# A change to a kernel

A Trainium2 kernel in Tile. Each change is traced through the code before it is run; then its result is given, and at the end why.

## The inputs

From the reference program:

~~~python
D_MODEL = 2048
BATCH = 1
SEQ = 256
DEPTH = 1
ATT_HEAD_DIM = 64
ATT_Q_HEADS = 16
ATT_KV_HEADS = 4
ATT_GROUP = ATT_Q_HEADS // ATT_KV_HEADS
WINDOW = 128
ATT_BLOCK = WINDOW
ATT_WIDTH = ATT_Q_HEADS * ATT_HEAD_DIM
KV_WIDTH = ATT_KV_HEADS * ATT_HEAD_DIM
POOL_WINDOWS = (2, 4, 8, 16)
POOL_GROUPS = len(POOL_WINDOWS)
POOL_WIDTH = D_MODEL // 2
POOL_GROUP_DIM = POOL_WIDTH // POOL_GROUPS
D_INNER = D_MODEL
SSM_HEAD_DIM = 64
SSM_HEADS = D_INNER // SSM_HEAD_DIM
SSM_GROUPS = 4
HEADS_PER_GROUP = SSM_HEADS // SSM_GROUPS
D_STATE = 128
CONV_K = 4
CHUNK = 128
CONV_CH = D_INNER + 2 * SSM_GROUPS * D_STATE
N_BRANCH = 3
D_FF = -(-8 * D_MODEL // (3 * 256)) * 256
EPS = 1e-6
IN_WIDTHS = (ATT_WIDTH, KV_WIDTH, KV_WIDTH, POOL_WIDTH, D_INNER, CONV_CH, SSM_HEADS, N_BRANCH * D_MODEL)
IN_COLS = sum(IN_WIDTHS)
kernel_name = 'hybrid_gated_swa_pool_ssd_block'
_drawn_inputs = setup_inputs
def setup_inputs(seed: int = 0) -> dict:
    key = jax.random.key(seed)
    ks = jax.random.split(key, 24)
    f32 = jnp.float32
    def nrm(k, shape, scale):
        return jax.random.normal(k, shape, f32) * scale
    dt0 = jnp.exp(jax.random.uniform(ks[6], (DEPTH, SSM_HEADS), f32, np.log(1e-3), np.log(1e-1)))
    dt_bias = dt0 + jnp.log(-jnp.expm1(-dt0))
    a_log = jnp.log(jax.random.uniform(ks[7], (DEPTH, SSM_HEADS), f32, 1.0, 16.0))
    return {
        'x': nrm(ks[0], (BATCH, SEQ, D_MODEL), 1.0),
        'ln1_w': 1.0 + nrm(ks[1], (DEPTH, D_MODEL), 0.05),
        'w_in': nrm(ks[2], (DEPTH, D_MODEL, IN_COLS), D_MODEL ** -0.5),
        'attn_sink': nrm(ks[3], (DEPTH, ATT_Q_HEADS), 0.5),
        'conv_w': nrm(ks[4], (DEPTH, CONV_K, CONV_CH), CONV_K ** -0.5),
        'conv_b': nrm(ks[5], (DEPTH, CONV_CH), 0.02),
        'dt_bias': dt_bias,
        'a_log': a_log,
        'd_skip': 1.0 + nrm(ks[8], (DEPTH, SSM_HEADS), 0.1),
        'ssm_norm_w': 1.0 + nrm(ks[9], (DEPTH, D_INNER), 0.05),
        'pool_w': nrm(ks[10], (DEPTH, POOL_GROUPS, POOL_GROUP_DIM, POOL_GROUP_DIM), POOL_GROUP_DIM ** -0.5),
        'pool_scale': 1.0 + nrm(ks[11], (DEPTH, POOL_WIDTH), 0.1),
        'w_attn_br': nrm(ks[12], (DEPTH, ATT_WIDTH, D_MODEL), ATT_WIDTH ** -0.5),
        'w_pool_br': nrm(ks[13], (DEPTH, POOL_WIDTH, D_MODEL), POOL_WIDTH ** -0.5),
        'w_ssm_br': nrm(ks[14], (DEPTH, D_INNER, D_MODEL), D_INNER ** -0.5),
        'w_out': nrm(ks[15], (DEPTH, D_MODEL, D_MODEL), D_MODEL ** -0.5),
        'ln2_w': 1.0 + nrm(ks[16], (DEPTH, D_MODEL), 0.05),
        'w_gate_up': nrm(ks[17], (DEPTH, D_MODEL, 2 * D_FF), D_MODEL ** -0.5),
        'w_down': nrm(ks[18], (DEPTH, D_FF, D_MODEL), D_FF ** -0.5),
        'final_w': 1.0 + nrm(ks[19], (D_MODEL,), 0.05),
    }
def setup_inputs(seed=0):
    import zlib
    import numpy as np
    out = dict(_drawn_inputs(seed))
    spreads = {}
    factors = {'attn_sink': 8.0, 'conv_b': 4.188}
    for name, (base, spread) in spreads.items():
        noise = np.random.default_rng([zlib.crc32(name.encode()), seed]).standard_normal(out[name].shape)
        drawn = base * np.exp(spread * noise) if base else spread * noise
        out[name] = __import__('jax').numpy.asarray(drawn.astype(out[name].dtype))
    for name, factor in factors.items():
        out[name] = (out[name] * factor).astype(out[name].dtype)
    return out
~~~

## The kernel

This version passes the check below.

~~~python
from collections import deque
from contextlib import ExitStack
import numpy as np
import concourse.bass as bass
import concourse.tile as tile
from concourse import mybir
from concourse._compat import with_exitstack
F32 = mybir.dt.float32
F32R = mybir.dt.float32r
AF = mybir.ActivationFunctionType
ALU = mybir.AluOpType
AX = mybir.AxisListType
P = 128
D = 2048
SEQ = 256
T = SEQ // P
EPS = 1e-6
KD = D // P
HD = 64
KVH = 4
QG = 4
C_Q = 0
C_K = 1024
C_V = 1280
C_U = 1536
C_Z = 2560
C_XBC = 4608
C_DT = 7680
C_G = 7712
NB = 512
POOL_WINDOWS = (2, 4, 8, 16)
PADW = 16
SSM_HEADS = 32
GROUPS = 4
HPG = 8
DFF = 5632
FB = DFF // NB
FF_PARTS = (range(0, 4), range(4, 8), range(8, FB))
NEG = -1e30
K_LE = 0
K_GT = 128
K_MC = 256
K_MP = 384
K_IV = 512
K_N = K_IV + 4 * PADW
def constants():
    c = np.zeros((P, K_N), np.float32)
    r = np.arange(P)
    c[:, K_LE:K_LE + P] = r[:, None] <= r[None, :]
    c[:, K_GT:K_GT + P] = r[:, None] > r[None, :]
    c[:, K_MC:K_MC + P] = np.where(r[None, :] > r[:, None], 0.0, NEG)
    c[:, K_MP:K_MP + P] = np.where(r[None, :] <= r[:, None], 0.0, NEG)
    for g, w in enumerate(POOL_WINDOWS):
        n = np.minimum(np.arange(PADW) + 1, w).astype(np.float32)
        c[:, K_IV + g * PADW:K_IV + (g + 1) * PADW] = np.float32(1.0) / n
    return np.concatenate([np.eye(P, dtype=np.float32), c], axis=1)
@with_exitstack
def hybrid_block(ctx: ExitStack, tc: tile.TileContext, ins, out):
    nc = tc.nc
    pe, dve, act, pool, sp = nc.tensor, nc.vector, nc.scalar, nc.gpsimd, nc.sync
    const = ctx.enter_context(tc.tile_pool(name="const", bufs=1))
    wpool = ctx.enter_context(tc.tile_pool(name="wpool", bufs=1))
    work = ctx.enter_context(tc.tile_pool(name="work", bufs=1))
    small = ctx.enter_context(tc.tile_pool(name="small", bufs=1))
    ps_acc = ctx.enter_context(tc.tile_pool(name="ps_acc", bufs=4, space=bass.MemoryType.PSUM))
    ps_tr = ctx.enter_context(tc.tile_pool(name="ps_tr", bufs=2, space=bass.MemoryType.PSUM))
    ps_sm = ctx.enter_context(tc.tile_pool(name="ps_sm", bufs=2, space=bass.MemoryType.PSUM))
    def k4(shape, dt=F32, name="k4"):
        return work.tile([P, *shape], dt, tag="k4", name=name, bufs=25)
    def k2(shape, dt=F32, name="k2", tag="k2", bufs=6):
        return work.tile([P, *shape], dt, tag=tag, name=name, bufs=bufs)
    def k1(shape, dt=F32, name="k1", tag="k1", bufs=6):
        return work.tile([P, *shape], dt, tag=tag, name=name, bufs=bufs)
    def tiny(shape, name, bufs=2):
        return small.tile([P, *shape], F32, tag=name, name=name, bufs=bufs)
    def acc():
        return ps_acc.tile([P, NB], F32, tag="acc", name="acc")
    def tr():
        return ps_tr.tile([P, NB], F32, tag="tr", name="tr")
    def sm():
        return ps_sm.tile([P, NB], F32, tag="sm", name="sm")
    def bc(ap, shape):
        while ap.ndim < len(shape):
            ap = ap.unsqueeze(ap.ndim)
        return ap.broadcast_to(shape)
    tasks = deque()
    def side(n=1):
        for _ in range(min(n, len(tasks))):
            tasks.popleft()()
    def split(src, hi, lo, scale=None):
        if scale is None:
            act.copy(hi, src)
            dve.tensor_tensor(lo, src, hi.bitcast(F32), ALU.subtract)
        else:
            act.activation(hi, src, AF.Copy, scale=scale)
            dve.scalar_tensor_tensor(lo, src, scale, hi.bitcast(F32), ALU.mult, ALU.subtract)
    def weights(loads, shape):
        raw = wpool.tile([P, *shape], F32, tag="raw", name="raw", bufs=3)
        for to, src in loads:
            sp.dma_start(to(raw), src)
        n, cols = shape
        parts = []
        for h in range(2):
            a, b = h * (n // 2), (h + 1) * (n // 2)
            hi = wpool.tile([P, b - a, cols], F32R, tag="whi", name="whi", bufs=4)
            lo = wpool.tile([P, b - a, cols], F32R, tag="wlo", name="wlo", bufs=4)
            split(raw[:, a:b], hi, lo)
            parts.append((a, b, hi, lo))
        return parts
    def rows(w, k0, n, c0, cols):
        return w[k0 * P:(k0 + n) * P, c0:c0 + cols].rearrange("(k p) c -> p k c", p=P)
    class Parts:
        def __init__(self, n, name):
            self.t = [
                (k4([4, SEQ], F32R, f"{name}_hi"), k4([4, SEQ], F32R, f"{name}_lo")) for _ in range(n // 4)
            ]
        def hi(self, k):
            return self.t[k // 4][0][:, k % 4, :]
        def lo(self, k):
            return self.t[k // 4][1][:, k % 4, :]
        def two(self, k):
            hi, lo = self.t[k // 4]
            return hi[:, k % 4:k % 4 + 2, :], lo[:, k % 4:k % 4 + 2, :]
    def three(o, xh, xl, yh, yl, first, last):
        pe.matmul(o, lhsT=xh, rhs=yh, start=first, stop=False)
        pe.matmul(o, lhsT=xh, rhs=yl, start=False, stop=False)
        pe.matmul(o, lhsT=xl, rhs=yh, start=False, stop=last)
    def tokens_block(a, nk, loads_of, cols, before=None):
        accs = [acc() for _ in range(T)]
        step = 8 if cols <= 256 else 4
        for i in range(0, nk, step):
            n = min(step, nk - i)
            if before is not None:
                before(i)
            for s, e, hi, lo in weights(loads_of(i, n), [n, cols]):
                for t in range(T):
                    tok = slice(t * P, (t + 1) * P)
                    for j in range(e - s):
                        k = i + s + j
                        three(
                            accs[t][:, :cols], a.hi(k)[:, tok], a.lo(k)[:, tok], hi[:, j, :], lo[:, j, :],
                            k == 0, k == nk - 1,
                        )
                side()
        return accs
    def plain_loads(w, k0, c0, cols):
        return lambda i, n: [(lambda r: r[:, :, :], rows(w, k0 + i, n, c0, cols))]
    def channels_block(a, loads_of):
        accs = [acc() for _ in range(2)]
        for i in range(0, KD, 8):
            for s, e, hi, lo in weights(loads_of(i), [8, 256]):
                for j in range(e - s):
                    k = i + s + j
                    for c in range(2):
                        wh, wl = hi[:, j, c * P:(c + 1) * P], lo[:, j, c * P:(c + 1) * P]
                        three(accs[c][:, :SEQ], wh, wl, a.hi(k), a.lo(k), k == 0, k == KD - 1)
                side()
        return accs
    def plain_loads_c(w, c0):
        return lambda i: [(lambda r: r[:, :, :], rows(w, i, 8, c0, 256))]
    w_in = ins["w_in"][0]
    x_in = ins["x"][0].rearrange("(t p) c -> p t c", p=P)
    ones = const.tile([P, P], F32, name="ones")
    pool.memset(ones, 1.0)
    warm = sm()
    for _ in range(9):
        pe.matmul(warm[:, :P], lhsT=ones, rhs=ones, start=True, stop=True)
    ident = const.tile([P, P], F32, name="ident")
    cst = const.tile([P, K_N], F32, name="cst")
    xs4 = [k4([T, NB], F32, "x") for _ in range(4)]
    vec = k2([2, P], F32, name="vec")
    r0 = 0
    VEC = {}
    for name, n in (("ln2_w", 16), ("ssm_norm_w", 16), ("pool_scale", 8), ("conv_b", 24)):
        VEC[name] = r0, n
        r0 += n
    n_vec = r0
    def vec_load(name):
        a, n = VEC[name]
        pool.dma_start(vec[a:a + n, 0, :], ins[name][0].rearrange("(a c) -> a c", c=P))
    act.dma_start(ident, ins["cst"][:, :P])
    ln1 = k2([P], F32, "ln1")
    sp.dma_start(ln1[:KD, :], ins["ln1_w"][0].rearrange("(a c) -> a c", c=P))
    sp.dma_start(xs4[0], x_in[:, :, 0:NB])
    act.activation(tiny([1], "junk1"), ones[:, :1], AF.Square)
    vecs = const.tile([P, n_vec + 96], F32, name="vecs")
    vt = sm()
    ln1c = const.tile([P, KD], F32, name="ln1c")
    pe.transpose(vt[:, :KD], ln1[:KD, :], ident[:KD, :KD])
    dve.tensor_copy(ln1c, vt[:, :KD])
    def vcol(name, i):
        return vecs[:, VEC[name][0] + i:VEC[name][0] + i + 1]
    def convw(tap, i):
        c = n_vec + tap * 24 + i
        return vecs[:, c:c + 1]
    def rsqrt(ss, n, shape, name, more=EPS):
        v = tiny(shape, f"{name}_v", 1)
        r = tiny(shape, f"{name}_r", 1)
        q = tiny(shape, f"{name}_q", 1)
        dve.tensor_scalar(v, ss, 1.0 / n, more, ALU.mult, ALU.add)
        act.activation(r, v, AF.Sqrt)
        dve.reciprocal(r, r)
        dve.tensor_tensor(q, r, r, ALU.mult)
        dve.tensor_tensor(q, q, v, ALU.mult)
        dve.tensor_scalar(q, q, -0.5, 1.5, ALU.mult, ALU.add)
        dve.tensor_tensor(r, r, q, ALU.mult)
        return r
    def transposed(block, k0, dst, scale=None):
        for kk in range(0, 4, 2):
            p = tr().rearrange("p (k s) -> p k s", k=2)
            for k in range(2):
                for t in range(T):
                    pe.transpose(
                        p[:, k, t * P:(t + 1) * P], block[:, t, (kk + k) * P:(kk + k + 1) * P], ident
                    )
            if scale is None:
                hi, lo = dst.two(k0 + kk)
                split(p, hi, lo)
            else:
                for k in range(2):
                    kt = k0 + kk + k
                    split(p[:, k, :], dst.hi(kt), dst.lo(kt), scale(kt))
    def turn(block, k0, dst, scale=None):
        tt = k4([4, SEQ], F32, "tt")
        src = block.rearrange("p t (k j c) -> p t k j c", k=4, j=4)
        to = tt.rearrange("p k (t i s) -> p t k i s", t=T, i=4)
        def squares(rows_):
            for i in rows_:
                for j in range(4):
                    dve.transpose(to[32 * j:32 * j + 32, :, :, i, :], src[32 * i:32 * i + 32, :, :, j, :])
        def parts():
            if scale is None:
                hi, lo = dst.t[k0 // 4]
                split(tt, hi, lo)
            else:
                for k in range(4):
                    split(tt[:, k, :], dst.hi(k0 + k), dst.lo(k0 + k), scale(k0 + k))
        return [lambda: squares((0, 1)), lambda: squares((2, 3)), parts]
    h = Parts(KD, "h")
    ss1 = tiny([T, 4], "ss1", 1)
    def h_chunk(j):
        if j < 3:
            sp.dma_start(xs4[j + 1], x_in[:, :, (j + 1) * NB:(j + 2) * NB])
        transposed(xs4[j], 4 * j, h, lambda k: ln1c[:, k:k + 1])
        for t in range(T):
            junk = k2([NB], F32, "junk")
            if t:
                act.activation(junk, xs4[j][:, t, :], AF.Square, accum_out=ss1[:, t, j:j + 1])
            else:
                dve.scalar_tensor_tensor(
                    junk, xs4[j][:, t, :], 1.0, xs4[j][:, t, :], ALU.mult, ALU.mult, accum_out=ss1[:, t, j:j + 1]
                )
    le = cst[:, K_LE:K_LE + P]
    heads = const.tile([P, 3, SSM_HEADS], F32, name="heads")
    sink = const.tile([P, 16], F32, name="sink")
    nsink = const.tile([P, 16], F32, name="nsink")
    gt_r = const.tile([P, P], F32R, name="gt_r")
    rst = const.tile([P, SEQ], F32, name="rst")
    for name in ("ln2_w", "ssm_norm_w", "pool_scale", "conv_b"):
        vec_load(name)
    pool.dma_start(vec[:96, 1, :], ins["conv_w"][0].rearrange("k (a c) -> (k a) c", c=P))
    for i, name in enumerate(("dt_bias", "a_log", "d_skip")):
        pool.dma_start(heads[:, i, :], ins[name][0].partition_broadcast(P))
    pool.dma_start(sink, ins["attn_sink"][0].partition_broadcast(P))
    pool.dma_start(cst, ins["cst"][:, P:])
    def vdt_loads(i, n):
        return [
            (lambda r: r[:, :, 0:256], rows(w_in, i, n, C_V, 256)),
            (lambda r: r[:, :, 256:288], rows(w_in, i, n, C_DT, 32)),
        ]
    vdt = tokens_block(h, KD, vdt_loads, 288, lambda i: h_chunk(i // 4))
    ssum1 = tiny([T], "ssum1", 1)
    dve.tensor_reduce(ssum1, ss1, AX.X, ALU.add)
    rstd1 = rsqrt(ssum1, D, [T], "rs1")
    diag = k2([T, P], F32, "diag")
    for t in range(T):
        dve.tensor_scalar(diag[:, t, :], ident, rstd1[:, t:t + 1], None, ALU.mult)
    rp = sm()
    pe.matmul(rp[:, :SEQ], lhsT=ones, rhs=diag.rearrange("p a b -> p (a b)"), start=True, stop=True)
    dve.tensor_copy(rst, rp[:, :SEQ])
    v = work.tile([P, T, 256], F32, tag="v", name="v", bufs=1)
    dt_in = tiny([T, SSM_HEADS], "dt_in", 1)
    for t, a in enumerate(vdt):
        act.mul(v[:, t, :], a[:, 0:256], rstd1[:, t:t + 1])
        dve.scalar_tensor_tensor(
            dt_in[:, t, :], a[:, 256:288], rstd1[:, t:t + 1], heads[:, 0, :], ALU.mult, ALU.add
        )
    hs = [T, SSM_HEADS]
    dt = tiny(hs, "dt", 1)
    dta = tiny(hs, "dta", 1)
    dta_hi = small.tile([P, *hs], F32R, tag="dta_hi", name="dta_hi", bufs=1)
    dta_lo = tiny(hs, "dta_lo", 1)
    dec = tiny([2, SSM_HEADS], "dec", 1)
    def times():
        e_ = tiny(hs, "sp_e", 1)
        s_ = tiny(hs, "sp_s", 1)
        s2 = tiny(hs, "sp_s2", 1)
        pl = tiny(hs, "sp_p", 1)
        dve.scalar_tensor_tensor(e_, dt_in, -1.0, dt_in, ALU.mult, ALU.min)
        first = act.activation(e_, e_, AF.Exp)
        with tc.issue_after(first.ins):
            ea = const.tile([P, SSM_HEADS], F32, name="ea")
            act.activation(ea, heads[:, 1, :], AF.Exp)
        dve.tensor_scalar(s_, e_, 2.0, None, ALU.add)
        dve.reciprocal(s_, s_)
        dve.tensor_tensor(s_, s_, e_, ALU.mult)
        dve.tensor_tensor(s2, s_, s_, ALU.mult)
        top = 19
        dve.tensor_scalar(pl, s2, 2.0 / top, 2.0 / (top - 2), ALU.mult, ALU.add)
        for m in range(top - 4, 0, -2):
            dve.tensor_tensor(pl, pl, s2, ALU.mult)
            dve.tensor_scalar(pl, pl, 2.0 / m, None, ALU.add)
        dve.tensor_tensor(pl, pl, s_, ALU.mult)
        done = dve.scalar_tensor_tensor(dt, dt_in, 0.0, pl, ALU.max, ALU.add)
        dve.scalar_tensor_tensor(dta, dt, -1.0, ea.unsqueeze(1).broadcast_to([P, *hs]), ALU.mult, ALU.mult)
        dve.tensor_copy(dta_hi, dta)
        dve.tensor_tensor(dta_lo, dta, dta_hi.bitcast(F32), ALU.subtract)
        with tc.issue_after(done.ins):
            dve.tensor_scalar(nsink, sink, -1.0, None, ALU.mult)
            dve.tensor_copy(gt_r, cst[:, K_GT:K_GT + P])
    def times_sums():
        cs = sm()
        pe.matmul(cs[:, :SSM_HEADS], lhsT=le, rhs=dta[:, 1, :], start=True, stop=True)
        pe.matmul(
            cs[:, SSM_HEADS:2 * SSM_HEADS], lhsT=cst[:, K_GT:K_GT + P], rhs=dta[:, 0, :], start=True, stop=True
        )
        act.activation(dec.rearrange("p a b -> p (a b)"), cs[:, :2 * SSM_HEADS], AF.Exp)
    def vec_turn():
        vt2 = sm()
        pe.transpose(vt2[:, :n_vec], vec[:n_vec, 0, :], ident[:n_vec, :n_vec])
        pe.transpose(vt2[:, P:P + 96], vec[:96, 1, :], ident[:96, :96])
        dve.tensor_copy(vecs[:, :n_vec], vt2[:, :n_vec])
        dve.tensor_copy(vecs[:, n_vec:], vt2[:, P:P + 96])
    tasks.extend((times, vec_turn, *[lambda: None] * 5, times_sums))
    kT = [k1([SEQ], F32, "kT", "tk", 16) for _ in range(KVH)]
    qT = [k1([SEQ], F32, "qT", "tk", 16) for _ in range(8)]
    for c, a in enumerate(channels_block(h, plain_loads_c(w_in, C_K))):
        for n in range(2):
            half = slice(n * HD, (n + 1) * HD)
            for to in range(2):
                dve.tensor_tensor(
                    kT[2 * c + n][to * HD:(to + 1) * HD, :], a[half, :SEQ], rst[half, :], ALU.mult
                )
    for b in range(4):
        for c, a in enumerate(channels_block(h, plain_loads_c(w_in, C_Q + 256 * b))):
            dve.scalar_tensor_tensor(qT[2 * b + c], a[:, :SEQ], HD ** -0.5, rst, ALU.mult, ALU.mult)
    att = Parts(8, "att")
    att_s, att_p = {}, {}
    def att_scores(j):
        for n in range(T):
            nk = n + 1
            keys = slice(0, SEQ) if n else slice(0, P)
            w = nk * P
            S = k4([QG, w], F32, "S")
            att_s[j, n] = S
            mask = cst[:, K_MC:K_MC + SEQ] if n else cst[:, K_MP:K_MP + P]
            Sv = S.rearrange("p (i two) k -> p two i k", two=2)
            for par in range(2):
                half = slice(par * HD, (par + 1) * HD)
                p = tr()
                for i in range(2):
                    pe.matmul(
                        p[:, i * w:(i + 1) * w],
                        lhsT=qT[2 * j + i][half, n * P:(n + 1) * P],
                        rhs=kT[j][half, keys],
                        start=True,
                        stop=True,
                    )
                dve.tensor_tensor(
                    Sv[:, par],
                    p[:, :2 * w].rearrange("p (h k) -> p h k", h=2),
                    mask.unsqueeze(1).broadcast_to([P, 2, w]),
                    ALU.add,
                )
            nm = tiny([QG], "nm")
            den = tiny([QG], "den")
            es = tiny([QG], "es")
            dve.tensor_reduce(nm, S, AX.X, ALU.max, negate=True)
            dve.tensor_tensor(nm, nm, nsink[:, 4 * j:4 * j + 4], ALU.min)
            dve.tensor_tensor(es, sink[:, 4 * j:4 * j + 4], nm, ALU.add)
            for i in range(QG):
                act.activation(
                    S[:, i, :], S[:, i, :], AF.Exp, bias=nm[:, i:i + 1], accum_out=den[:, i:i + 1]
                )
            act.activation(es, es, AF.Exp)
            dve.tensor_tensor(den, den, es, ALU.add)
            dve.reciprocal(den, den)
            dve.tensor_tensor(S, S, bc(den, [P, QG, w]), ALU.mult)
    def att_turn(j, n):
        for s in range(n + 1):
            p = tr()
            for i in range(QG):
                pe.transpose(p[:, i * P:(i + 1) * P], att_s[j, n][:, i, s * P:(s + 1) * P], ident)
            pt = k2([QG, P], F32, "pt")
            (act.copy if s else dve.tensor_copy)(pt.rearrange("p a b -> p (a b)"), p)
            att_p[j, n, s] = pt.rearrange("p (i two) q -> p two i q", two=2)
    def att_values(j):
        o = sm()
        ov = o.rearrange("p (i s) -> p i s", i=2)
        for n in range(T):
            for par in range(2):
                for s in range(n + 1):
                    pe.matmul(
                        ov[par * HD:(par + 1) * HD, :, n * P:(n + 1) * P],
                        lhsT=v[:, s, j * HD:(j + 1) * HD],
                        rhs=att_p[j, n, s][:, par],
                        start=s == 0,
                        stop=s == n,
                    )
        hi, lo = att.two(2 * j)
        split(ov, hi, lo)
    tasks.append(lambda: att_scores(0))
    for j in range(KVH):
        if j + 1 < KVH:
            tasks.append(lambda j=j: att_scores(j + 1))
        tasks.append(lambda j=j: (att_turn(j, 0), att_turn(j, 1)))
        tasks.append(lambda j=j: att_values(j))
    def conv(a, ci, dst):
        x = k1([SEQ], F32, "cx", "cv", 4)
        c = k1([SEQ], F32, "cv", "cv", 4)
        dve.tensor_tensor(x, a[:, :SEQ], rst, ALU.mult)
        act.activation(c, x, AF.Identity, scale=convw(3, ci), bias=vcol("conv_b", ci))
        for tap in (2, 1, 0):
            d = 3 - tap
            dve.scalar_tensor_tensor(
                c[:, d:], x[:, :SEQ - d], convw(tap, ci), c[:, d:], ALU.mult, ALU.add
            )
        act.activation(dst, c, AF.Silu)
    BT, CT = [], []
    for b in range(4):
        for c, a in enumerate(channels_block(h, plain_loads_c(w_in, C_XBC + D + 256 * b))):
            d = k1([SEQ], F32, "bcT", "tk", 16)
            conv(a, 16 + 2 * b + c, d)
            (BT if b < 2 else CT).append(d)
    mix = {}
    def mix_decays(c, g):
        dd = []
        for part in (dta_hi, dta_lo):
            d = k4([HPG, P], F32R, "dd")
            dve.tensor_tensor(
                d,
                le.unsqueeze(1).broadcast_to([P, HPG, P]),
                bc((part.bitcast(F32) if part.dtype == F32R else part)[:, c, g * HPG:(g + 1) * HPG], [P, HPG, P]),
                ALU.mult,
            )
            dd.append(d)
        mix[c, g] = dd
    def mix_product(c, g):
        tok = slice(c * P, (c + 1) * P)
        p = sm()
        pe.matmul(p[:, :P], lhsT=BT[g][:, tok], rhs=CT[g][:, tok], start=True, stop=True)
        cb = k1([P], F32, "cb", "cb", 2)
        dve.tensor_tensor(cb, p[:, :P], le, ALU.mult)
        mt = k4([HPG, P], F32, "mt")
        for hh in range(0, HPG, 4):
            p = sm()
            for i, d in enumerate(mix[c, g]):
                pe.matmul(p, lhsT=gt_r, rhs=d[:, hh:hh + 4, :], start=i == 0, stop=i == 1)
            m_ = mt[:, hh:hh + 4, :]
            act.activation(m_, p.rearrange("p (a b) -> p a b", a=4), AF.Exp)
            dve.tensor_tensor(m_, m_, cb.unsqueeze(1).broadcast_to([P, 4, P]), ALU.mult)
        mix[c, g] = mt
    bnat = k2([GROUPS, P], F32, "bnat", "bnat", 1)
    def b_turn():
        p = tr()
        for g in range(GROUPS):
            pe.transpose(p[:, g * P:(g + 1) * P], BT[g][:, :P], ident)
        act.copy(bnat.rearrange("p a b -> p (a b)"), p)
    ys = []
    hv = [P, HPG, HD]
    xdts, sts = {}, {}
    def heads_of(ap):
        return ap.rearrange("p (h d) -> p h d", h=HPG)
    def ssd_turn(c, g, xT):
        y = ys[g]
        p = tr()
        for i in range(4):
            pe.transpose(p[:, i * P:(i + 1) * P], xT[i][:, c * P:(c + 1) * P], ident)
        yv = heads_of(y[:, c, :])
        act.copy(y[:, c, :], p)
        xdt = xdts[c, g] = k2([HPG, HD], F32, "xdt")
        dve.tensor_tensor(xdt, yv, bc(dt[:, c, g * HPG:(g + 1) * HPG], hv), ALU.mult)
        pool.tensor_tensor(yv, yv, bc(heads[:, 2, g * HPG:(g + 1) * HPG], hv), ALU.mult)
    def ssd_diag(c, g):
        p = sm()
        xdt, mt = xdts[c, g], mix[c, g]
        for i in range(HPG):
            pe.matmul(p[:, i * HD:(i + 1) * HD], lhsT=mt[:, i, :], rhs=xdt[:, i, :], start=True, stop=True)
        dve.tensor_tensor(ys[g][:, c, :], p, ys[g][:, c, :], ALU.add)
        if c == 0:
            dve.tensor_tensor(xdt, xdt, bc(dec[:, 1, g * HPG:(g + 1) * HPG], hv), ALU.mult)
    def ssd_state(g):
        p = sm()
        pe.matmul(p, lhsT=bnat[:, g, :], rhs=xdts[0, g].rearrange("p a b -> p (a b)"), start=True, stop=True)
        st = sts[g] = k2([NB], F32, "st")
        act.copy(st, p)
    def ssd_off(g):
        p = sm()
        pe.matmul(p, lhsT=CT[g][:, P:], rhs=sts[g], start=True, stop=True)
        off = k2([HPG, HD], F32, "off")
        dve.tensor_tensor(off, heads_of(p), bc(dec[:, 0, g * HPG:(g + 1) * HPG], hv), ALU.mult)
        yv = heads_of(ys[g][:, 1, :])
        pool.tensor_tensor(yv, yv, off, ALU.add)
    tasks.append(b_turn)
    for g in range(GROUPS):
        for c in range(T):
            tasks.append(lambda c=c, g=g: mix_decays(c, g))
            tasks.append(lambda c=c, g=g: mix_product(c, g))
        xT = []
        for b in range(2):
            for c, a in enumerate(channels_block(h, plain_loads_c(w_in, C_XBC + 512 * g + 256 * b))):
                d = k1([SEQ], F32, "xT", "xT", 4)
                conv(a, 4 * g + 2 * b + c, d)
                xT.append(d)
        ys.append(k4([T, NB], F32, "y"))
        for c in range(T):
            tasks.append(lambda c=c, g=g, xT=xT: ssd_turn(c, g, xT))
        tasks.append(lambda g=g: ssd_diag(0, g))
        tasks.append(lambda g=g: (ssd_diag(1, g), ssd_state(g)))
        tasks.append(lambda g=g: ssd_off(g))
    m4 = []
    def gate(br, j):
        sg = k4([T, NB], F32, "sg")
        for t, a in enumerate(tokens_block(h, KD, plain_loads(w_in, 0, C_G + br * D + j * NB, NB), NB)):
            act.activation(sg[:, t, :], a, AF.Sigmoid, scale=rstd1[:, t:t + 1])
        return sg
    def branch(br, j, a_parts, w, sg):
        if br == 0:
            m4.append(k4([T, NB], F32, "m"))
        nk = w.shape[0] // P
        for t, a in enumerate(tokens_block(a_parts, nk, plain_loads(w, 0, j * NB, NB), NB)):
            if br == 0:
                dve.tensor_tensor(m4[j][:, t, :], a, sg[:, t, :], ALU.mult)
            else:
                dve.tensor_tensor(sg[:, t, :], a, sg[:, t, :], ALU.mult)
                (dve if j == 3 else pool).tensor_tensor(m4[j][:, t, :], m4[j][:, t, :], sg[:, t, :], ALU.add)
    for j in range(4):
        sg = gate(0, j)
        branch(0, j, att, ins["w_attn_br"][0], sg)
    side(len(tasks))
    po = Parts(8, "po")
    def pool_mix(pair):
        pw = ins["pool_w"][0].rearrange("g (c p) d -> p (g c) d", p=P)
        g0 = pair[0][0]
        w2 = weights([(lambda r: r[:, :, :], pw[:, 2 * g0:2 * g0 + 4])], [4, 256])
        for (g, mhi, mlo), (_, _, wh, wl) in zip(pair, w2):
            p = sm().rearrange("p (k s) -> p k s", k=2)
            for d in range(2):
                cols = slice(d * P, (d + 1) * P)
                for c in range(2):
                    three(p[:, d, :], wh[:, c, cols], wl[:, c, cols], mhi[:, c, :], mlo[:, c, :], c == 0, c == 1)
            for d in range(2):
                k = 2 * g + d
                split(p[:, d, :], po.hi(k), po.lo(k), vcol("pool_scale", k))
    pair = []
    for g, win in enumerate(POOL_WINDOWS):
        U = k4([2, PADW + SEQ], F32, "U")
        pool.memset(U[:, :, :PADW], 0.0)
        for c, a in enumerate(channels_block(h, plain_loads_c(w_in, C_U + 256 * g))):
            dve.tensor_tensor(U[:, c, PADW:], a[:, :SEQ], rst, ALU.mult)
        src, sh = U, 1
        while sh < win:
            s = k4([2, PADW + SEQ], F32, "Us")
            lo_ = 2 * sh - 1
            pool.tensor_tensor(s[:, :, lo_:], src[:, :, lo_:], src[:, :, lo_ - sh:PADW + SEQ - sh], ALU.add)
            src, sh = s, 2 * sh
        mx = k2([2, SEQ], F32, "mx")
        sv = src[:, :, PADW:]
        dve.scalar_tensor_tensor(mx, sv, 1.0 / win, U[:, :, PADW:], ALU.mult, ALU.subtract)
        fx = tiny([2, PADW], "fx")
        iv = cst[:, K_IV + g * PADW:K_IV + (g + 1) * PADW].unsqueeze(1).broadcast_to([P, 2, PADW])
        dve.tensor_tensor(fx, sv[:, :, :PADW], iv, ALU.mult)
        dve.tensor_tensor(mx[:, :, :PADW], fx, U[:, :, PADW:2 * PADW], ALU.subtract)
        hi, lo = k2([2, SEQ], F32R, "mx_hi"), k2([2, SEQ], F32R, "mx_lo")
        split(mx, hi, lo)
        pair.append((g, hi, lo))
        if g % 2:
            tasks.extend((*[lambda: None] * 4, lambda pair=pair: pool_mix(pair)))
            pair = []
    sg_pool = [gate(1, 0)]
    side(len(tasks))
    for j in range(4):
        if j:
            sg_pool.append(gate(1, j))
        branch(1, j, po, ins["w_pool_br"][0], sg_pool[j])
    ssg = tiny([T, GROUPS], "ssg", 1)
    ssm = Parts(KD, "ssm")
    for g in range(GROUPS):
        for t, a in enumerate(tokens_block(h, KD, plain_loads(w_in, 0, C_Z + g * NB, NB), NB)):
            sz = k2([NB], F32, "sz")
            act.activation(sz, a, AF.Silu, scale=rstd1[:, t:t + 1])
            dve.tensor_tensor(ys[g][:, t, :], ys[g][:, t, :], sz, ALU.mult)
            junk = k2([NB], F32, "junk")
            act.activation(junk, ys[g][:, t, :], AF.Square, accum_out=ssg[:, t, g:g + 1])
        def finish(g=g):
            rstd = rsqrt(ssg[:, :, g], NB, [T], "rsg")
            for t in range(T):
                dve.tensor_scalar(ys[g][:, t, :], ys[g][:, t, :], rstd[:, t:t + 1], None, ALU.mult)
        tasks.append(finish)
        tasks.extend(turn(ys[g], 4 * g, ssm, lambda k: vcol("ssm_norm_w", k)))
    sg_ssm = [gate(2, j) for j in range(2)]
    side(len(tasks))
    for j in range(4):
        branch(2, j, ssm, ins["w_ssm_br"][0], sg_ssm[j])
        if j + 2 < 4:
            sg_ssm.append(gate(2, j + 2))
        if j == 1:
            mp = Parts(KD, "mp")
            for i in range(2):
                tasks.extend(turn(m4[i], 4 * i, mp))
        elif j > 1:
            tasks.extend(turn(m4[j], 4 * j, mp))
    x2 = []
    for j in range(4):
        xj = k4([T, NB], F32, "x2")
        sp.dma_start(xj, x_in[:, :, j * NB:(j + 1) * NB])
        x2.append(xj)
    ss2 = tiny([T, 4], "ss2", 1)
    x2p = Parts(KD, "x2p")
    for j in range(4):
        for t, a in enumerate(tokens_block(mp, KD, plain_loads(ins["w_out"][0], 0, j * NB, NB), NB)):
            dve.tensor_tensor(x2[j][:, t, :], a, x2[j][:, t, :], ALU.add)
            junk = k2([NB], F32, "junk")
            act.activation(junk, x2[j][:, t, :], AF.Square, accum_out=ss2[:, t, j:j + 1])
        tasks.extend(turn(x2[j], 4 * j, x2p, lambda k: vcol("ln2_w", k)))
    ssum2 = tiny([T], "ssum2", 1)
    dve.tensor_reduce(ssum2, ss2, AX.X, ALU.add)
    rstd2 = rsqrt(ssum2, D, [T], "rs2")
    wgu, wd = ins["w_gate_up"][0], ins["w_down"][0]
    fw = [k1([256], F32, "fw", "tk", 16) for _ in range(8)]
    for i, f_ in enumerate(fw):
        sp.dma_start(f_, ins["final_w"][i * 256:(i + 1) * 256].partition_broadcast(P))
    ss3 = tiny([T, 4], "ss3", 1)
    def down(j, c0, cols, i, accs):
        for t, a in enumerate(accs):
            x_ = x2[j][:, t, c0:c0 + cols]
            dve.tensor_tensor(x_, a[:, :cols], x_, ALU.add)
            if i is not None:
                junk = k2([cols], F32, "junk")
                act.activation(junk, x_, AF.Square, accum_out=ss3[:, t, i:i + 1])
                for c in range(c0, c0 + cols, 256):
                    dve.tensor_tensor(
                        x2[j][:, t, c:c + 256], x2[j][:, t, c:c + 256], fw[(j * NB + c) // 256], ALU.mult
                    )
    for some in FF_PARTS:
        f = Parts(4 * len(some), "f")
        for i, b in enumerate(some):
            a_ = k4([T, NB], F32, "ff")
            for t, a in enumerate(tokens_block(x2p, KD, plain_loads(wgu, 0, b * NB, NB), NB)):
                act.activation(a_[:, t, :], a, AF.Silu, scale=rstd2[:, t:t + 1])
            if b == FB - 1:
                act.activation(tiny([1], "junk1"), a_[:, 1, :1], AF.Square)
                act.activation(tiny([1], "junk1"), rstd2[:, :1], AF.Sqrt)
            for t, a in enumerate(tokens_block(x2p, KD, plain_loads(wgu, 0, DFF + b * NB, NB), NB)):
                dve.scalar_tensor_tensor(
                    a_[:, t, :], a, rstd2[:, t:t + 1], a_[:, t, :], ALU.mult, ALU.mult
                )
            tasks.extend(turn(a_, 4 * i, f))
        k0, nk = 4 * some[0], 4 * len(some)
        last = some[-1] == FB - 1
        for j in range(3 if last else 4):
            down(j, 0, NB, j if last else None, tokens_block(f, nk, plain_loads(wd, k0, j * NB, NB), NB))
    down(3, 0, 256, 3, tokens_block(f, nk, plain_loads(wd, k0, 3 * NB, 256), 256))
    wl = []
    for i in range(0, nk, 8):
        n = min(8, nk - i)
        raw = wpool.tile([P, n, 256], F32, tag="raw", name="raw", bufs=3)
        sp.dma_start(raw, rows(wd, k0 + i, n, 3 * NB + 256, 256))
        for b in range(0, n, 4):
            hi, lo = k4([4, 256], F32R, "wl_hi"), k4([4, 256], F32R, "wl_lo")
            split(raw[:, b:b + 4], hi, lo)
            wl.append((hi, lo))
    part = tiny([T], "part", 1)
    dve.tensor_reduce(part, ss3, AX.X, ALU.add)
    dve.tensor_scalar(part, part, 1.0 / D, EPS, ALU.mult, ALU.add)
    out_v = out[0].rearrange("(t p) c -> p t c", p=P)
    for t in range(T):
        tok = slice(t * P, (t + 1) * P)
        o = acc()[:, :256]
        for k in range(nk):
            hi, lo = wl[k // 4]
            three(o, f.hi(k)[:, tok], f.lo(k)[:, tok], hi[:, k % 4, :], lo[:, k % 4, :], k == 0, k == nk - 1)
        x_ = x2[3][:, t, 256:]
        dve.tensor_tensor(x_, o, x_, ALU.add)
        junk = k2([256], F32, "junk")
        ss = tiny([1], "ss_last")
        dve.scalar_tensor_tensor(junk, x_, 1.0, x_, ALU.mult, ALU.mult, accum_out=ss)
        rstd = rsqrt(ss, D, [1], "rs3", part[:, t:t + 1])
        for j in range(4):
            if j == 3:
                dve.scalar_tensor_tensor(x_, x_, rstd, fw[7], ALU.mult, ALU.mult)
                act.mul(x2[j][:, t, :256], x2[j][:, t, :256], rstd)
            elif j == 1:
                act.mul(x2[j][:, t, :], x2[j][:, t, :], rstd)
            else:
                dve.tensor_scalar(x2[j][:, t, :], x2[j][:, t, :], rstd, None, ALU.mult)
            sp.dma_start(out_v[:, t, j * NB:(j + 1) * NB], x2[j][:, t, :])
_INS = [
    "x", "ln1_w", "w_in", "attn_sink", "conv_w", "conv_b", "dt_bias", "a_log", "d_skip", "ssm_norm_w",
    "pool_w", "pool_scale", "w_attn_br", "w_pool_br", "w_ssm_br", "w_out", "ln2_w", "w_gate_up", "w_down",
    "final_w",
]
def kernel(**inputs):
    import concourse.bacc as bacc
    from concourse.bass_utils import run_bass_kernel_spmd
    nc = bacc.Bacc("TRN2", target_bir_lowering=False, num_devices=1)
    arrays, aps = {}, {}
    given = {name: np.ascontiguousarray(inputs[name]) for name in _INS}
    given["cst"] = constants()
    for name, a in given.items():
        arrays[f"in_{name}_dram"] = a
        aps[name] = nc.dram_tensor(f"in_{name}_dram", a.shape, mybir.dt.from_np(a.dtype), kind="ExternalInput").ap()
    out = nc.dram_tensor("out_0_dram", (1, SEQ, D), F32, kind="ExternalOutput").ap()
    with tile.TileContext(nc) as tc:
        hybrid_block(tc, aps, out)
    r = run_bass_kernel_spmd(nc, [arrays], core_ids=[0])
    return r.results[0]["out_0_dram"]
~~~

## The check

Each version is built for the chip and then run in the instruction-level simulator with its race detector on. The run must end, and the outputs must be finite and agree with the reference within bounds. A version can fail by a data race, a semaphore race, a deadlock, NaN or inf, wrong values, a read of memory that it has not written, or a refusal by the build. The simulator fills memory that was never written with NaN and refuses most reads of bytes that still belong to an earlier tile. Tile gives a tile its slot at its first write; tiles of one tag take their slots in the order in which the code first writes them, while other ready work may be reordered; a deadlock over slots is found when the kernel is built.

## Change 1, to the kernel above

~~~diff
--- before.py
+++ after.py
@@ -35,6 +35,7 @@
 HPG = 8
 DFF = 5632
 FB = DFF // NB
+SHARE = 1.4 / 1024
 FF_PARTS = (range(0, 4), range(4, 8), range(8, FB))
 NEG = -1e30
 K_LE = 0
@@ -84,9 +85,21 @@
             ap = ap.unsqueeze(ap.ndim)
         return ap.broadcast_to(shape)
     tasks = deque()
-    def side(n=1):
-        for _ in range(min(n, len(tasks))):
-            tasks.popleft()()
+    spare = [0.0]
+    def later(fn, cost=0.0):
+        tasks.append((fn, cost))
+    def pause(cost):
+        tasks.append((lambda: None, cost))
+    def side(share):
+        spare[0] = min(spare[0] + share, 4.0)
+        if tasks and spare[0] > 0:
+            fn, cost = tasks.popleft()
+            spare[0] -= cost
+            fn()
+    def finish_tasks():
+        while tasks:
+            tasks.popleft()[0]()
+        spare[0] = 0.0
     def split(src, hi, lo, scale=None):
         if scale is None:
             act.copy(hi, src)
@@ -141,7 +154,7 @@
                             accs[t][:, :cols], a.hi(k)[:, tok], a.lo(k)[:, tok], hi[:, j, :], lo[:, j, :],
                             k == 0, k == nk - 1,
                         )
-                side()
+                side((e - s) * cols * SHARE)
         return accs
     def plain_loads(w, k0, c0, cols):
         return lambda i, n: [(lambda r: r[:, :, :], rows(w, k0 + i, n, c0, cols))]
@@ -154,7 +167,7 @@
                     for c in range(2):
                         wh, wl = hi[:, j, c * P:(c + 1) * P], lo[:, j, c * P:(c + 1) * P]
                         three(accs[c][:, :SEQ], wh, wl, a.hi(k), a.lo(k), k == 0, k == KD - 1)
-                side()
+                side((e - s) * 256 * SHARE)
         return accs
     def plain_loads_c(w, c0):
         return lambda i: [(lambda r: r[:, :, :], rows(w, i, 8, c0, 256))]
@@ -235,7 +248,9 @@
             else:
                 for k in range(4):
                     split(tt[:, k, :], dst.hi(k0 + k), dst.lo(k0 + k), scale(k0 + k))
-        return [lambda: squares((0, 1)), lambda: squares((2, 3)), parts]
+        later(lambda: squares((0, 1)), 2.0)
+        later(lambda: squares((2, 3)), 2.0)
+        later(parts, 1.2)
     h = Parts(KD, "h")
     ss1 = tiny([T, 4], "ss1", 1)
     def h_chunk(j):
@@ -331,7 +346,10 @@
         pe.transpose(vt2[:, P:P + 96], vec[:96, 1, :], ident[:96, :96])
         dve.tensor_copy(vecs[:, :n_vec], vt2[:, :n_vec])
         dve.tensor_copy(vecs[:, n_vec:], vt2[:, P:P + 96])
-    tasks.extend((times, vec_turn, *[lambda: None] * 5, times_sums))
+    later(times, 4.0)
+    later(vec_turn, 0.3)
+    pause(9.0)
+    later(times_sums)
     kT = [k1([SEQ], F32, "kT", "tk", 16) for _ in range(KVH)]
     qT = [k1([SEQ], F32, "qT", "tk", 16) for _ in range(8)]
     for c, a in enumerate(channels_block(h, plain_loads_c(w_in, C_K))):
@@ -386,35 +404,42 @@
             dve.tensor_tensor(den, den, es, ALU.add)
             dve.reciprocal(den, den)
             dve.tensor_tensor(S, S, bc(den, [P, QG, w]), ALU.mult)
-    def att_turn(j, n):
-        for s in range(n + 1):
-            p = tr()
-            for i in range(QG):
-                pe.transpose(p[:, i * P:(i + 1) * P], att_s[j, n][:, i, s * P:(s + 1) * P], ident)
-            pt = k2([QG, P], F32, "pt")
-            (act.copy if s else dve.tensor_copy)(pt.rearrange("p a b -> p (a b)"), p)
-            att_p[j, n, s] = pt.rearrange("p (i two) q -> p two i q", two=2)
+    def att_turn(j, n, rows_):
+        if rows_[0] == 0:
+            att_p[j, n] = k4([n + 1, QG, P], F32, "pt")
+        src = att_s[j, n].rearrange("p h (s b k) -> p h s b k", s=n + 1, b=4)
+        to = att_p[j, n].rearrange("p s h (a q) -> p h s a q", a=4)
+        for i in rows_:
+            for b in range(4):
+                dve.transpose(to[32 * b:32 * b + 32, :, :, i, :], src[32 * i:32 * i + 32, :, :, b, :])
     def att_values(j):
         o = sm()
         ov = o.rearrange("p (i s) -> p i s", i=2)
         for n in range(T):
+            pt = att_p[j, n].rearrange("p s (i two) q -> p s two i q", two=2)
             for par in range(2):
                 for s in range(n + 1):
                     pe.matmul(
                         ov[par * HD:(par + 1) * HD, :, n * P:(n + 1) * P],
                         lhsT=v[:, s, j * HD:(j + 1) * HD],
-                        rhs=att_p[j, n, s][:, par],
+                        rhs=pt[:, s, par],
                         start=s == 0,
                         stop=s == n,
                     )
         hi, lo = att.two(2 * j)
         split(ov, hi, lo)
-    tasks.append(lambda: att_scores(0))
+    later(lambda: att_scores(0), 6.5)
     for j in range(KVH):
         if j + 1 < KVH:
-            tasks.append(lambda j=j: att_scores(j + 1))
-        tasks.append(lambda j=j: (att_turn(j, 0), att_turn(j, 1)))
-        tasks.append(lambda j=j: att_values(j))
+            later(lambda j=j: att_scores(j + 1), 6.5)
+        later(lambda j=j: att_turn(j, 0, (0, 1, 2, 3)), 3.2)
+        later(lambda j=j: att_turn(j, 1, (0, 1)), 2.7)
+        later(lambda j=j: att_turn(j, 1, (2, 3)), 2.7)
+        later(lambda j=j: att_values(j), 0.6)
+    done = [0]
+    def note():
+        done[0] = 1
+    later(note)
     def conv(a, ci, dst):
         x = k1([SEQ], F32, "cx", "cv", 4)
         c = k1([SEQ], F32, "cv", "cv", 4)
@@ -471,13 +496,14 @@
     xdts, sts = {}, {}
     def heads_of(ap):
         return ap.rearrange("p (h d) -> p h d", h=HPG)
-    def ssd_turn(c, g, xT):
-        y = ys[g]
-        p = tr()
-        for i in range(4):
-            pe.transpose(p[:, i * P:(i + 1) * P], xT[i][:, c * P:(c + 1) * P], ident)
-        yv = heads_of(y[:, c, :])
-        act.copy(y[:, c, :], p)
+    def ssd_turn(g, xT, rows_):
+        src = xT.rearrange("p k (c j t) -> p c k j t", c=T, j=4)
+        to = ys[g].rearrange("p c (k i s) -> p c k i s", k=4, i=4)
+        for i in rows_:
+            for j in range(4):
+                dve.transpose(to[32 * j:32 * j + 32, :, :, i, :], src[32 * i:32 * i + 32, :, :, j, :])
+    def ssd_x(c, g):
+        yv = heads_of(ys[g][:, c, :])
         xdt = xdts[c, g] = k2([HPG, HD], F32, "xdt")
         dve.tensor_tensor(xdt, yv, bc(dt[:, c, g * HPG:(g + 1) * HPG], hv), ALU.mult)
         pool.tensor_tensor(yv, yv, bc(heads[:, 2, g * HPG:(g + 1) * HPG], hv), ALU.mult)
@@ -501,23 +527,25 @@
         dve.tensor_tensor(off, heads_of(p), bc(dec[:, 0, g * HPG:(g + 1) * HPG], hv), ALU.mult)
         yv = heads_of(ys[g][:, 1, :])
         pool.tensor_tensor(yv, yv, off, ALU.add)
-    tasks.append(b_turn)
+    later(b_turn)
     for g in range(GROUPS):
-        for c in range(T):
-            tasks.append(lambda c=c, g=g: mix_decays(c, g))
-            tasks.append(lambda c=c, g=g: mix_product(c, g))
-        xT = []
+        xT = k4([4, SEQ], F32, "xT")
         for b in range(2):
             for c, a in enumerate(channels_block(h, plain_loads_c(w_in, C_XBC + 512 * g + 256 * b))):
-                d = k1([SEQ], F32, "xT", "xT", 4)
-                conv(a, 4 * g + 2 * b + c, d)
-                xT.append(d)
-        ys.append(k4([T, NB], F32, "y"))
-        for c in range(T):
-            tasks.append(lambda c=c, g=g, xT=xT: ssd_turn(c, g, xT))
-        tasks.append(lambda g=g: ssd_diag(0, g))
-        tasks.append(lambda g=g: (ssd_diag(1, g), ssd_state(g)))
-        tasks.append(lambda g=g: ssd_off(g))
+                conv(a, 4 * g + 2 * b + c, xT[:, 2 * b + c, :])
+            spare[0] -= 3.4
+        def start(g=g, xT=xT):
+            ys.append(k4([T, NB], F32, "y"))
+            ssd_turn(g, xT, (0, 1))
+        later(start, 2.7)
+        later(lambda g=g: mix_decays(0, g), 2.3)
+        later(lambda g=g, xT=xT: ssd_turn(g, xT, (2, 3)), 2.7)
+        later(lambda g=g: mix_product(0, g), 1.4)
+        later(lambda g=g: (mix_decays(1, g), ssd_x(0, g)), 2.9)
+        later(lambda g=g: (mix_product(1, g), ssd_x(1, g)), 2.0)
+        later(lambda g=g: ssd_diag(0, g), 1.2)
+        later(lambda g=g: (ssd_diag(1, g), ssd_state(g)), 0.6)
+        later(lambda g=g: ssd_off(g), 0.6)
     m4 = []
     def gate(br, j):
         sg = k4([T, NB], F32, "sg")
@@ -536,8 +564,10 @@
                 (dve if j == 3 else pool).tensor_tensor(m4[j][:, t, :], m4[j][:, t, :], sg[:, t, :], ALU.add)
     for j in range(4):
         sg = gate(0, j)
+        while not done[0]:
+            tasks.popleft()[0]()
         branch(0, j, att, ins["w_attn_br"][0], sg)
-    side(len(tasks))
+    finish_tasks()
     po = Parts(8, "po")
     def pool_mix(pair):
         pw = ins["pool_w"][0].rearrange("g (c p) d -> p (g c) d", p=P)
@@ -575,10 +605,11 @@
         split(mx, hi, lo)
         pair.append((g, hi, lo))
         if g % 2:
-            tasks.extend((*[lambda: None] * 4, lambda pair=pair: pool_mix(pair)))
+            pause(9.0)
+            later(lambda pair=pair: pool_mix(pair), 2.4)
             pair = []
     sg_pool = [gate(1, 0)]
-    side(len(tasks))
+    finish_tasks()
     for j in range(4):
         if j:
             sg_pool.append(gate(1, j))
@@ -596,10 +627,10 @@
             rstd = rsqrt(ssg[:, :, g], NB, [T], "rsg")
             for t in range(T):
                 dve.tensor_scalar(ys[g][:, t, :], ys[g][:, t, :], rstd[:, t:t + 1], None, ALU.mult)
-        tasks.append(finish)
-        tasks.extend(turn(ys[g], 4 * g, ssm, lambda k: vcol("ssm_norm_w", k)))
+        later(finish, 1.5)
+        turn(ys[g], 4 * g, ssm, lambda k: vcol("ssm_norm_w", k))
     sg_ssm = [gate(2, j) for j in range(2)]
-    side(len(tasks))
+    finish_tasks()
     for j in range(4):
         branch(2, j, ssm, ins["w_ssm_br"][0], sg_ssm[j])
         if j + 2 < 4:
@@ -607,9 +638,9 @@
         if j == 1:
             mp = Parts(KD, "mp")
             for i in range(2):
-                tasks.extend(turn(m4[i], 4 * i, mp))
+                turn(m4[i], 4 * i, mp)
         elif j > 1:
-            tasks.extend(turn(m4[j], 4 * j, mp))
+            turn(m4[j], 4 * j, mp)
     x2 = []
     for j in range(4):
         xj = k4([T, NB], F32, "x2")
@@ -622,7 +653,7 @@
             dve.tensor_tensor(x2[j][:, t, :], a, x2[j][:, t, :], ALU.add)
             junk = k2([NB], F32, "junk")
             act.activation(junk, x2[j][:, t, :], AF.Square, accum_out=ss2[:, t, j:j + 1])
-        tasks.extend(turn(x2[j], 4 * j, x2p, lambda k: vcol("ln2_w", k)))
+        turn(x2[j], 4 * j, x2p, lambda k: vcol("ln2_w", k))
     ssum2 = tiny([T], "ssum2", 1)
     dve.tensor_reduce(ssum2, ss2, AX.X, ALU.add)
     rstd2 = rsqrt(ssum2, D, [T], "rs2")
@@ -655,7 +686,7 @@
                 dve.scalar_tensor_tensor(
                     a_[:, t, :], a, rstd2[:, t:t + 1], a_[:, t, :], ALU.mult, ALU.mult
                 )
-            tasks.extend(turn(a_, 4 * i, f))
+            turn(a_, 4 * i, f)
         k0, nk = 4 * some[0], 4 * len(some)
         last = some[-1] == FB - 1
         for j in range(3 if last else 4):
~~~

### Trace

1. The diff, in order.
   - `SHARE` is added, and `side` becomes a budget: `spare` is capped at 4.0 and at most one task runs per call. `later`, `pause` and `finish_tasks` are new.
   - The two `side()` calls pass shares: 4·256 or 2·512 columns give 1.4, and the 288-column block gives 0.79.
   - `turn` queues its three parts itself.
   - `times` and `vec_turn` get costs, and a `pause(9.0)` stands before `times_sums`.
   - `att_turn` uses DVE 32×32 transposes into a `k4` tile `pt` (it was PE into `tr`, then `k2`). `att_values` indexes the new layout. A `done` flag is added.
   - `ssd_turn` uses DVE transposes. `xT` is now one `k4` tile per group (the tag `xT` goes). The mix and SSD tasks are reordered, and `ys` is appended inside a task.
   - `finish_tasks` replaces `side(len(tasks))`. The pool section gets `pause(9.0)`.

2. Early tasks: is `vecs` written before `conv` reads it? The `vdt` block makes 8 calls on an empty queue, so `spare` reaches 4.0. In the K block, side 1 runs `times` (0 left), side 2 runs `vec_turn` (1.1 left) and side 3 takes the pause (−6.5). Side 4 gives −5.1, then Q block 0 gives −3.7, −2.3, −0.9 and 0.5, where `times_sums` runs. All three come before the attention tasks and every `conv`. The local `done` in `times` is separate from the later list.

3. Attention through the BC loop, starting from `spare` 4.0. Side 1 runs scores 0 (−2.5), side 3 scores 1 (−6.2), side 8 turn(0,0), side 10 turn(0,1)a, side 12 turn(0,1)b, side 14 values 0, side 15 scores 2 (−5.1).
   Does tag `tk` (16 slots) overrun? `kT` and `qT` hold 12 and `bcT` adds 8, in pairs after sides 4, 8, 12 and 16. Scores 0 and 1 release six before the fifth `bcT`, leaving 12 live after the sixth. After side 16, three old tiles plus eight are live. Slots come from a free pool, so the still-live `kT[3]` blocks nothing.

4. Layout of `att_turn`. For n=1, S is [128, 4, 256] and `src` is p, h, s=2, b=4, k=32. `to` comes from [128, 2, 4, 128] viewed as p, h, s, a=4, q=32. The call writes `to[32b:32b+32, :, :, i, :]` from `src[32i:32i+32, :, :, b, :]`, both [32, 4, 2, 32]. Query block i moves to the free axis and key block b to the partitions, which is the full transpose. For n=0, s has size 1.
   Rows (0,1) then (2,3) cover all of `pt`, and the tile is made at the call with row 0. The Trainium skill's Vector page says the DVE transposes 32×32 blocks independently; the 16 placed calls supply the block movement. Each has one SBUF input, so the two-input quadrant hang does not arise. `pt[:, s, par]` is [128, 2, 128] with heads i·2+par, as before.

5. Layout of `ssd_turn`. `src` is p, c=2, k=4, j=4, t=32 over [128, 4, 256]; `to` is p, c, k, i, s over [128, 2, 512]. Channel block i and token block j swap, landing at channel k·128+32i, which is what the four PE transposes gave. `start` does rows 0,1 and a later task rows 2,3. `ssd_x(0)` is queued after both, so no half is read unwritten. FIFO order makes `ys[g]` index g.

6. Is `att` complete when `branch(0, 0, att, …)` reads it? By hand: SSM group 0 runs turn(1,0) and turn(1,1)a; group 1 turn(1,1)b; group 2 values 1 and scores 3; group 3 turn(2,0). `gate(0,0)` runs turn(2,1) a and b and values 2. Then `while not done[0]` pops turn 3, values 3 and `note`. Every `att` part is therefore written in program order before the branch's first matmul.

7. `k4` has 25 slots, and now also carries `pt` and `xT`. Can the live count in code order exceed 25?
   - End of SSM group 3: h 8, att 2, S 4, pt 1, xT 4 = 19. The peak in `gate(0,0)` and the drain is 21, at the two `pt` of head group 3 beside sg; after it h 8, att 4, xT 4, sg 1 = 17.
   - `branch(0,0)`: `b_turn`, `start` 0, decays, second half; with m, 20, then 19 once sg is released.
   - `branch(0,1)` ends with y 2, xT 3, dd 2, m 2, sg 1, h 8, att 4 = 22.
   - `gate(0,3)`, at mix_product(1): h 8, att 4, xT 1, y 3, m 3, dd 2, mt 2 = 23.
   - `branch(0,3)`: diag, off, `start` 3, decays, then m: h 8, att 4, xT 1, y 4, dd 2, sg 1, m 4 = 24.
   After that att and sg go, and `finish_tasks` runs group 3 from 19. The peak of 24 fits, so no first write waits on a release that comes after it. Tile size stays 4 KiB: `pt` and `xT` are each 1024 floats at most, and removing tag `xT` frees 4 KiB.

8. Pool section, `k2` with 6 slots. The first pair holds four `mx_hi`/`mx_lo`; g=2 adds mx, hi and lo, seven in code order. When does `pool_mix` run? `spare` is 4 after g=1; g=2's sides give −5, −3.6, −2.2, −0.8; g=3's first side gives 0.6 and runs it. The old four empty tasks put it at that same side. The seventh write waits for `pool_mix`'s matmuls, which need only `wpool`, `sm` and `po`; none is a first write in `k2` and none reads that late `lo`. Ready work may pass the waiting write, so no cycle forms. The second `pool_mix` runs at side 5 of `gate(1,0)`, also as before.

9. Later turns. Is any `Parts` read before its turn? With `spare` near 4, three parts costing 2, 2 and 1.2 run on the first three sides (4→2, 3.4→1.4, 2.8→1.6). `mp` tiles 0 and 1 need six sides of the eight in `branch(2,2)`, and the budget stays positive (0.6 after the sixth). `mp` tile 3 is read at k=12, after six sides. `x2p` is the same. The last `f` part has three groups, with its last tile read at k=8, after four sides. `finish_tasks` closes the `ssm` case. Slot counts there match the old order, since tasks land on the same sides.

10. Other tags. In `k2`, two xdt, st and off are live at most per group, under six. `mix_product` asks for `sm` three times in sequence, each consumed at once. `tr` loses users. Queued tasks take no `acc`. Pool works on SBUF tiles, never PSUM. All lambdas bind j, g, xT and pair by default argument.

11. Weighing: transposes are exact, orders hold, and slots peak at 24 of 25. The riskiest new access is the read of `att` in `branch(0, 0, …)`, closed by `while not done[0]`; next is the `k4` peak at the last `m`. The forecast is a pass, with remaining doubt in the slot counting.

Verdict before the run: it passes the check (chance of passing: 86 in 100).

### Result

The version passed the check.

## Why change 1 passed

A near version read memory that it had not written, or went out of bounds:

~~~text
RuntimeError: Attempt to read data for sbuf tensor att_hi_1057 (id: 141) accessed memory that's potentially conflicting with
  - pt_1500 (line 70, id: 197)
~~~

From that version to this one:

~~~diff
--- before.py
+++ after.py
@@ -437,4 +437,8 @@
         later(lambda j=j: att_turn(j, 1, (2, 3)), 2.7)
         later(lambda j=j: att_values(j), 0.6)
+    done = [0]
+    def note():
+        done[0] = 1
+    later(note)
     def conv(a, ci, dst):
         x = k1([SEQ], F32, "cx", "cv", 4)
@@ -561,4 +565,6 @@
     for j in range(4):
         sg = gate(0, j)
+        while not done[0]:
+            tasks.popleft()[0]()
         branch(0, j, att, ins["w_attn_br"][0], sg)
     finish_tasks()
~~~

The easiest place to break is the read of `att` in `branch(0, j, att, ...)`. `side(share)` now runs one task only when `spare[0]` is positive, so attention tasks drift late.

Recounted from 4.0, `gate(0, 0)` ends with `att_values(2)` at 0.2. The three `att_turn` tasks of head group 3 and `att_values(3)` are still queued. `while not done[0]` then pops them through `note`, and FIFO order puts `att_values(3)` before the branch's first matmul.

Without that loop, `branch(0, 0, ...)` has four side calls. By the same count they run `att_turn(3, 0, ...)` and the first half of `att_turn(3, 1, ...)`, so its matmuls at k=6 and k=7 read halves of the second `att` pair that `split(ov, hi, lo)` has not written. The near version lacks only the flag lines and the loop. Its message names a read of `att_hi_1057` whose bytes potentially conflict with `pt_1500`, which fits an `att_hi` slot formerly held by a `pt` tile. That the tile is the second `att_hi` is likely. The rule is the check's: most reads of bytes that still belong to an earlier tile are refused.

On a chip. No chip run of this version is shown, and a pass in the simulator leaves that open.

The trace in hindsight. The forecast was right. Step 6 decided it; its task order recounts correctly.

False, all in step 7, under its own release rule:
- "S 4, pt 1, xT 4 = 19" at the end of SSM group 3: S is 3 after `att_turn(2, 0, ...)`, total 18.
- "the drain is 21": 20.
- "`branch(0,1)` ends with y 2, xT 3 ... = 22": the second half of `ssd_turn` runs at its last side, so xT 2, total 21.
- "diag, off, `start` 3, decays": diag and off of group 2 end in `gate(0, 3)`; `branch(0, 3, ...)` runs `start`, decays and the second half.
- "m 4 = 24": xT is 0, total 23.
- "from 19": 18.

Step 11 repeats "24 of 25": 23. The run settles the slot doubt.

To carry over. When queued work moves from a fixed count per call to a cost budget, replay the budget up to each consumer of a queued task's output, and look for a line that forces the remaining tasks before that read.
